# A change to a kernel

A Trainium2 kernel in raw Bass. Each change is traced through the code before it is run; then its result is given, and at the end why.

## The inputs

From the reference program:

~~~python
D_MODEL = 1024
BATCH = 1
SEQ = 256
DEPTH = 2
N_HEADS_MLA = 8
MLA_QK_NOPE = 64
MLA_QK_ROPE = 32
MLA_V = 64
MLA_Q_RANK = 768
MLA_KV_RANK = 256
MLA_QK = MLA_QK_NOPE + MLA_QK_ROPE
N_HEADS_SB = 8
SB_HEAD = 64
N_HEADS_MOBA = 8
MOBA_HEAD = 64
MOBA_BLOCK = 256
MOBA_TOPK = 3
MOBA_Q_CHUNK = 32
Q_BLOCK = 128
ROPE_THETA = 500000.0
PARTIAL_ROPE_DIM = MOBA_HEAD // 4
D_FF = 4 * D_MODEL
N_BRANCH = 3
EPS = 1e-6
NEG_INF = -1e30
W_MLA = N_HEADS_MLA * MLA_V
W_SB = N_HEADS_SB * SB_HEAD
W_MOBA = N_HEADS_MOBA * MOBA_HEAD
IN_SPLITS = (MLA_Q_RANK, MLA_KV_RANK, MLA_QK_ROPE, 3 * W_SB, 3 * W_MOBA, N_BRANCH * D_MODEL)
D_IN = sum(IN_SPLITS)
SPLIT_POINTS = [int(v) for v in np.cumsum(IN_SPLITS)[:-1]]
GRID_W = 64
CTX_LEN = 256
D_MIX = D_MODEL
W_F = D_MIX // 4
W_ATT = D_MIX // 4
W_CONV = D_MIX // 4
W_POOL = D_MIX // 4
HEAD_DIM = 64
N_HEADS = W_ATT // HEAD_DIM
N_KV_HEADS = N_HEADS // 2
GQA = N_HEADS // N_KV_HEADS
KV_DIM = N_KV_HEADS * HEAD_DIM
F_HEADS = 4
def setup_inputs(seed=0):
    out = dict(first_inputs(seed))
    for name, value in second_inputs(seed + 1).items():
        if name != "x":
            out[name + "_2"] = value
    return out
def setup_inputs(seed=0):
    import zlib
    import numpy as np
    out = dict(_drawn_inputs(seed))
    spreads = {}
    factors = {'norm1_g': 4.847,
     'q_norm_g': 8.0,
     'kv_norm_g': 8.0,
     'final_norm_g': 2.745,
     'ctx_2': 6.793,
     'b_mod_2': 2.819,
     'q_gain_2': 28.794,
     'k_gain_2': 29.594,
     'conv_b_2': 43.37,
     'pool_scale_2': 4.818}
    for name, (base, spread) in spreads.items():
        noise = np.random.default_rng([zlib.crc32(name.encode()), seed]).standard_normal(out[name].shape)
        drawn = base * np.exp(spread * noise) if base else spread * noise
        out[name] = __import__('jax').numpy.asarray(drawn.astype(out[name].dtype))
    for name, factor in factors.items():
        out[name] = (out[name] * factor).astype(out[name].dtype)
    return out
~~~

## The kernel

This version passes the check below. Parts that the changes do not touch are left out, as marked.

~~~python
from contextlib import ExitStack
import numpy as np
import concourse.bass as bass
from concourse import mybir
F32 = mybir.dt.float32
F32R = mybir.dt.float32r
BF16 = mybir.dt.bfloat16
I32 = mybir.dt.int32
ACT = mybir.ActivationFunctionType
ALU = mybir.AluOpType
AX_X = mybir.AxisListType.X
LN_EXP = "natural_log_exp_and_others"
P = 128
D = 1024
KT = D // P
S = 256
TT = S // P
DEPTH = 2
# ... lines 19 to 23 left out
CW = 256
RAW = 5
CHUNK_RING = 3
SPLIT = 2
SLOT = KT * CW
# ... lines 29 to 34 left out
MLA_SCALE = 1.0 / float(np.sqrt(QK))
HEAD_SCALE = 1.0 / 8.0
SBQ, SBK, SBV, QL, CKV, KPE = 0, 2, 4, 6, 9, 10
MBQ, MBK, MBV, UQ, UKV = 11, 13, 15, 17, 21
GB, WSB, GC, WMB, GA, WMLA, WOUT, FF = 22, 26, 28, 32, 34, 38, 40, 44
FF_ORDER = [("up", 0), ("up", 1), ("down", 0), ("up", 2), ("down", 1), ("up", 3), ("down", 2), ("down", 3)]
FF_STEPS = [(kind, q, c) for kind, q in FF_ORDER for c in range(4)]
N_CHUNKS = FF + len(FF_STEPS)
PAIR_STEP = [6, 8, 10, 12, 17, 19, 21, 23, 25, 27, 29, 31]
PAIR_LAG = 2
SB, MB, MLA = range(3)
N_NEXT = 8
# ... lines 47 to 49 left out
ADA_STEPS = (0, 1, 2, 3, 4, 6, 8, 9, 17, 18, 19, 20, 22, 23, 25, 26)
NEXT_STEPS = (29, 30, 31, 32, 33, 35, 36, 38)
MOD_STEPS = (0, 2, 4, 6, 9, 11, 13, 15, 18, 20, 22, 24)
UNIT_STEP = {("ada", n): j for n, j in enumerate(ADA_STEPS)}
UNIT_STEP.update({("next", n): j for n, j in enumerate(NEXT_STEPS)})
UNIT_STEP.update({("mod2", n): FF + j for n, j in enumerate(MOD_STEPS)})
UNITS = sorted(UNIT_STEP, key=UNIT_STEP.get)
def group_of(unit):
    kind, n = unit
    return ("mod2", n // 4) if kind == "mod2" else ("ada", 1 + n // 8) if kind == "ada" else ("next", 0)
GROUPS = list(dict.fromkeys(group_of(u) for u in UNITS))
# ... lines 61 to 67 stand in the diff
R_NEXT = R_MOD2 + N_MOD2
N_ROWS = R_NEXT + 2 * N_NEXT
GROUP_COLS = 16
def is_down(j):
    return j >= FF and FF_STEPS[j - FF][0] == "down"
def is_out(j):
    return WSB <= j < GC or WMB <= j < GA or WMLA <= j < WOUT
def units_of(j):
# ... lines 76 to 79 left out
    return 2 if is_out(j) else 1
RING = [sum(units_of(i) for i in range(j)) for j in range(N_CHUNKS + 1)]
DONE = [sum(max(1, units_of(i)) for i in range(j)) for j in range(N_CHUNKS + 1)]
# ... lines 83 to 85 left out
K_IDENT, K_ONES, K_TRI, K_BLK, K_PAST, K_NEG = (i * P for i in range(6))
# ... lines 87 to 118 left out
class Links:
    def __init__(self, engine, sem):
        self.engine, self.sem, self.n = engine, sem, 0
    def __call__(self, instruction):
        self.n += 1
        instruction.then_inc(self.sem, 1)
        self.engine.wait_ge(self.sem, self.n)
# ... lines 126 to 135 left out
class Memory:
# ... lines 137 to 142 left out
    def sem(self, name):
        s = self.stack.enter_context(self.nc.semaphore(f"{self.tag}_{name}"))
        self.sems.append(s)
# ... lines 146 to 156 left out
def start_program(nc, a, keep):
    with ExitStack() as stack:
# ... lines 159 to 161 left out
        ada = m.sb("ada", [P, N_NEXT, SLOT])
# ... lines 163 to 186 left out
        with nc.Block() as block:
            @block.sync
            def _(sp):
                sp.dma_start(k[:], a["consts1"]).then_inc(const_in, 16)
                sp.dma_start(x_tok[:], a["x"].rearrange("b (t p) d -> p (b t) d", p=P)).then_inc(x_in, 16)
                for v, src in enumerate((a["c"][0], a["c_2"][0], a["c_ctx_2"])):
                    sp.dma_start(c_rows[v * KT:(v + 1) * KT, :], src.rearrange("(k p) -> k p", p=P)).then_inc(c_in, 16)
                sp.dma_start(c_rows[3 * KT:3 * KT + 2 * N_NEXT, :],
                             a["b_ada"][0, 0:N_NEXT * CW].rearrange("(k p) -> k p", p=P)).then_inc(c_in, 16)
                sp.dma_start(pos_i[:], a["positions"]).then_inc(pos_in, 16)
                for g in range(N_NEXT):
                    sp.dma_start(ada[:, g], a["w_ada"][0, g * P:(g + 1) * P, 0:SLOT]).then_inc(ada_in[g], 16)
# ... lines 199 to 224 left out
            def _(act):
# ... lines 226 to 229 left out
                act.activation(c_exp[:], c_ps[:, 0:3 * KT], ACT.Exp, scale=-1.0).then_inc(c_expd, 1)
# ... lines 231 to 236 left out
                act.activation(half[:], ang[:], ACT.Sin, scale=0.5).then_inc(sin_ready, 1)
# ... lines 238 to 278 left out
def first_layers(nc, a, keep):
    with ExitStack() as stack:
        m = Memory(nc, stack, "first")
        raw = [m.sb(f"raw{i}", [P, SLOT]) for i in range(RAW)]
# ... lines 283 to 310 left out
        gate = m.sb("gate", [P, KT, S])
# ... lines 312 to 338 left out
        raw_in = [m.sem(f"raw_in{i}") for i in range(RAW + 1)]
        evacuated = [m.sem(f"evacuated{i}") for i in range(2)]
        hi_made, lo_made, half_used, unit_done = (m.sem(n) for n in ("hi_made", "lo_made", "half_used", "unit_done"))
        cols_turned, cols_ready, unit_summed, rows_copied, columns_done, group_kept, mod_read, mod2_kept = (
            m.sem(n) for n in ("cols_turned", "cols_ready", "unit_summed", "rows_copied", "columns_done", "group_kept",
# ... lines 344 to 349 left out
        scores_done, second_done, values_done = (m.sem(n) for n in ("scores_done", "second_done", "values_done"))
# ... lines 351 to 354 left out
        gate_ready, merge_added, merged_hi, merged_ready = (
            m.sem(n) for n in ("gate_ready", "merge_added", "merged_hi", "merged_ready"))
        ff_hi_made, ff_ready = m.sem("ff_hi_made"), m.sem("ff_ready")
        act_link, dve_link = m.sem("act_link"), m.sem("dve_link")
        k = keep.consts
        ident, ones = k[:, K_IDENT:K_IDENT + P], k[:, K_ONES:K_ONES + P]
        tri, past = k[:, K_TRI:K_TRI + P], k[:, K_PAST:K_PAST + P]
        eps_col = k[:, K_COL + COL_EPS:K_COL + COL_EPS + 1]
        one_col = k[:, K_ONES:K_ONES + 1]
# ... lines 364 to 378 stand in the diff
                around_moba = UNIT_STEP[kind, i] < MBQ or UNIT_STEP[kind, i] >= FF
                buffer = CHUNK_RING + UNITS.index((kind, i)) % (3 if around_moba else 2)
            place[kind, i] = buffer, len(came[buffer])
            before[kind, i] = came[buffer][-1] if came[buffer] else None
            came[buffer].append((kind, i))
        def shape_of(j):
            if j == KPE:
                return KT, QK
            if UQ <= j < UKV:
                return Q_RANK // P, 2 * QK
            if j == UKV:
                return KV_RANK // P, 1024
            if is_out(j):
                return 4, 512
            return KT, CW
        def source_of(j):
            if j < QL:
                return "w_in", 0, C_SB + j * CW
            if j < KPE:
                return "w_in", 0, C_QL + (j - QL) * CW
            if j == KPE:
                return "w_in", 0, C_KPE - HD
            if j < UQ:
                return "w_in", 0, C_MB + (j - MBQ) * CW
            if j < UKV:
                return "w_uq", 0, (j - UQ) * 2 * QK
            if j == UKV:
                return "w_ukv", 0, 0
            for name, first, gates in (("w_o_sb", WSB, 1), ("w_o_moba", WMB, 2), ("w_o_mla", WMLA, 0)):
                if first - 4 <= j < first:
                    return "w_in", 0, C_GATE + gates * D + (j - first + 4) * CW
                if first <= j < first + 2:
                    return name, 0, (j - first) * 512
            if j < FF:
                return "w_out", 0, (j - WOUT) * CW
            kind, q, c = FF_STEPS[j - FF]
            return ("w_ff1", 0, q * D + c * CW) if kind == "up" else ("w_ff2", q * D, c * CW)
        def view(t, j):
            nk, nc_ = shape_of(j)
            return t[:, 0:nk * nc_].rearrange("p (k c) -> p k c", k=nk)
        def half_columns(j, half):
            nk, nc_ = shape_of(j)
            n = nk // 2 * nc_
            return slice(half * n, half * n + n)
        def split_ahead(split, j, half):
            if j + SPLIT < N_CHUNKS:
# ... lines 425 to 428 left out
                    split(j + SPLIT, half)
        def landed(engine, item):
            buffer, n = place[item]
            engine.wait_ge(raw_in[buffer], 16 * (n + 1))
        def norms_before(j):
# ... lines 434 to 439 stand in the diff
            engine.wait_ge(evacuated[u % 2], u // 2 + 1)
        def pair_stage(j):
            return [(n, s) for s in (2, 1, 0) for n, at in enumerate(PAIR_STEP) if at + s * PAIR_LAG == j]
        def qkv(branch):
            return {SB: (sb_q, sb_k, sb_v), MB: (mb_q, mb_k, mb_v), MLA: (mla_q, mla_k, mla_v)}[branch]
# ... lines 445 to 452 left out
            t = {("mla", 0): keep.cos_mla, ("mla", 1): keep.sin_mla, ("mb", 0): keep.cos_mb,
                 ("mb", 1): keep.sin_mb}[kind, which]
            return t[lo:hi, :].rearrange("p (a t) -> p a t", a=1).broadcast_to([hi - lo, n, S])
        with nc.Fori(0, DEPTH) as layer:
            with nc.Block() as block:
# ... lines 458 to 489 stand in the diff
                            rows_in, 16)
# ... lines 491 to 498 stand in the diff
                        for t in range(nk):
                            if 2 * t in (0, nk):
                                pe.wait_ge(lo_made, 2 * j + 1 + (t > 0))
                            if first is not None:
                                pe.wait_ge(*first(t))
                            for n, (out, still, moving) in enumerate(outs):
# ... lines 505 to 508 left out
                                last = pe.matmul(out, still[1](t), moving[0](t), start=False,
                                                 stop=stop and t == nk - 1, skip_group_check=True)
                            if frees and 2 * t + 2 == nk:
                                last.then_inc(half_used, 1)
                        return last
                    def row_unit(unit):
                        kind, i = unit
                        members = GROUP_UNITS[group_of(unit)]
                        landed(pe, unit)
                        if unit == members[0]:
                            pe.wait_ge(group_kept, GROUPS.index(group_of(unit)))
                            pe.wait_ge(ssq_used, norms_before(UNIT_STEP[unit]))
                        w = raw[place[unit][0]]
                        if kind == "mod2":
# ... lines 523 to 525 left out
                        row_products(pe, rows_ps[:], keep.c_mod if kind == "mod2" else keep.c_ada, tiles,
                                     unit == members[0], unit == members[-1]).then_inc(unit_summed, 1)
                    def group_columns(n):
                        kind, i = GROUPS[n]
                        pe.wait_ge(rows_copied, n + 1)
                        sel = K_SEL + 4 if kind == "mod2" else K_SEL
# ... lines 532 to 540 left out
                    def latent_squares(norm):
                        lo, hi = (0, 6) if norm == NORM_Q else (6, 8)
                        for t in range(lo, hi, 2):
                            wait_evacuated(pe, RING[QL + t // 2])
# ... lines 545 to 549 left out
                    def scores(n):
                        branch, pair = n // 4, n % 4
                        q, kk, _ = qkv(branch)
                        if pair == 0:
                            for j in {SB: range(QL), MB: range(MBV, UQ), MLA: ()}[branch]:
                                wait_evacuated(pe, RING[j])
                            if branch == MB:
                                pe.wait_ge(rope_done, rope_no[MBV - 1] + 1)
                            if branch == MLA:
                                for e in range(6):
                                    wait_evacuated(pe, RING[UKV] + e)
# ... lines 561 to 600 left out
                    def values(n):
# ... lines 602 to 613 left out
                        last.then_inc(values_done, 1)
# ... lines 615 to 620 left out
                    def two(bank):
# ... lines 622 to 626 left out
                    def chunk(j):
# ... lines 628 to 638 left out
                        elif UQ <= j < UKV:
                            pe.wait_ge(lat_ready, 6)
                            by_features(j, two(bank_of(u))[0:QK], w, (lat_hi, lat_lo), 6, QK).then_inc(unit_done, 1)
# ... lines 642 to 664 left out
                        else:
# ... lines 666 to 670 left out
                            by_features(j, two(bank_of(u)), w, h, KT, first=first).then_inc(unit_done, 1)
# ... lines 672 to 690 left out
                def _(act):
                    link = Links(act, act_link)
                    def split(j, half):
# ... lines 694 to 700 left out
                        act.activation(w_hi[j % SPLIT][:, c], raw[j % CHUNK_RING][:, c], ACT.Copy).then_inc(
                            hi_made, 1)
                    def squares(norm):
                        for t in range(0, KT, 2):
                            if norm == NORM2:
                                wait_evacuated(act, RING[WOUT + t // 2])
                            act.activation(sq[:, t:t + 2, :], keep.x[:, t:t + 2, :], ACT.Square).then_inc(sq_ready, 1)
                    def rstd_start(norm, dim):
                        act.wait_ge(ssq_done, norm + 1)
                        link(act.activation(rstd[:], ssq, ACT.Ln, bias=eps_col, scale=1.0 / dim))
                        act.activation(rstd[:], rstd[:], ACT.Exp, scale=-0.5).then_inc(rstd_guess, 1)
                    def h_high(n):
                        for t in range(KT):
                            act.wait_ge(full_ready, 8 * n + t + 1)
                            shift = mod[:, 24 * n + t:24 * n + t + 1]
                            act.activation(h_hi[:, t, :], full[:, t, :], ACT.Identity, bias=shift).then_inc(
                                h_hi_made, 1)
                    def latent_high(norm):
                        lo, hi = (0, 6) if norm == NORM_Q else (6, 8)
                        act.wait_ge(lat_scaled, norm - NORM_Q + 1)
                        for t in range(lo, hi):
                            act.activation(lat_hi[:, t, :], lat[:, t, :], ACT.Copy,
                                           scale=cols[:, R_QN + t:R_QN + t + 1]).then_inc(lat_hi_made, 1)
                    def after_scores(n):
                        if n // 4 == SB:
# ... lines 726 to 731 left out
                            for i in range(2):
                                act.activation(z_soft[i], z_soft[i], ACT.Ln, bias=one_col).then_inc(z_ready, 1)
                        else:
                            for i in range(2):
                                act.wait_ge(max_ready, 2 * (n - 4) + i + 1)
                                act.activation(prob[i][:, 0:P], s_bank[i][:, 0:P], ACT.Exp, bias=nmax[:, i, 0:1],
                                               accum_out=psums[:, i, 0:1])
                                act.activation(prob[i][:, P:384], s_bank[i][:, P:384], ACT.Exp, bias=nmax[:, i, 1:2],
                                               accum_out=psums[:, i, 1:2]).then_inc(exp_ready, 1)
                    def after_second(n):
                        for i in range(2):
                            if n // 4 == SB:
                                act.wait_ge(arg_ready, 2 * n + i + 1)
                                act.activation(prob_t[i][:], prob_t[i][:], ACT.Exp).then_inc(arg_exp, 1)
# ... lines 746 to 748 left out
                    def after_values(n):
                        act.wait_ge(values_done, n + 1)
                        act.activation(o_hi[n // 4][:, n % 4, :], o_bank[:, 0:S], ACT.Copy).then_inc(o_hi_made, 1)
                    def evacuate(j):
                        if is_out(j) or WOUT <= j < FF or is_down(j):
                            return
                        for e in range(units_of(j)):
                            u = RING[j] + e
                            act.wait_ge(unit_done, DONE[j] + e + 1)
                            done, bank = evacuated[u % 2], dense[u % 2]
                            two = bank[:].rearrange("p (m t) -> p m t", m=2)
                            if j < SBV:
                                dst = (sb_q if j < SBK else sb_k)[:, 2 * (j % 2):2 * (j % 2) + 2, :]
                                act.activation(dst, two, ACT.Copy,
                                               scale=HEAD_SCALE if j < SBK else 1.0).then_inc(done, 1)
                            elif j in (SBV, SBV + 1, MBV, MBV + 1):
                                v, c = (sb_v, j - SBV) if j < QL else (mb_v, j - MBV)
                                act.activation(v[:, :, c * CW:(c + 1) * CW], two, ACT.Copy).then_inc(done, 1)
                            elif j == KPE:
                                act.activation(kpe[64:96, :], bank[64:96, 0:S], ACT.Copy).then_inc(done, 1)
                            elif j < KPE:
                                t = 2 * (j - QL)
                                act.activation(lat[:, t:t + 2, :], two, ACT.Copy)
                                act.activation(sq[:, t:t + 2, :], two, ACT.Square).then_inc(done, 1)
                            elif j < MBV:
                                act.activation(ropes[j][0], two, ACT.Copy,
                                               scale=HEAD_SCALE if j < MBK else 1.0).then_inc(done, 1)
                            elif j < UKV:
                                act.activation(mla_q[0:QK, 2 * (j - UQ):2 * (j - UQ) + 2, :], two[0:QK], ACT.Copy,
                                               scale=MLA_SCALE).then_inc(done, 1)
                            elif j == UKV and e < 4:
                                act.activation(mla_k[0:HD, 2 * e:2 * e + 2, :], two[0:HD], ACT.Copy).then_inc(done, 1)
                            elif j == UKV:
                                act.activation(mla_v[:, e - 4, :], bank[:], ACT.Copy).then_inc(done, 1)
                            elif j < WOUT:
# ... lines 784 to 790 stand in the diff
                                wait_evacuated(act, u)
                                if n >= 2:
                                    act.wait_ge(ff_ready, n - 1)
                                act.activation(relu_sq[n % 2], relu[n % 2], ACT.Square)
                                if c == 0 and q >= 2:
                                    act.wait_ge(unit_done, DONE[DOWN_END[q - 2]])
                                act.activation(ff_hi[q % 2][:, 2 * c:2 * c + 2, :], relu[n % 2],
                                               ACT.Square).then_inc(ff_hi_made, 1)
                    def copy_rows(n):
                        act.wait_ge(unit_summed, UNITS.index(GROUP_UNITS[GROUPS[n]][-1]) + 1)
                        if n:
                            act.wait_ge(columns_done, n)
                        act.activation(row_sums[:], rows_ps[:], ACT.Copy).then_inc(rows_copied, 1)
# ... lines 804 to 809 stand in the diff
                    for j in range(1, SPLIT):
                        for half in range(2):
                            split(j, half)
                    h_high(0)
                    for j in range(N_CHUNKS):
                        if j == FF:
                            squares(NORM2)
                            rstd_start(NORM2, D)
                            h_high(1)
                        for n, stage in pair_stage(j):
                            (after_scores, after_second, after_values)[stage](n)
                        for n in groups_at(j, 0):
                            copy_rows(n)
# ... lines 823 to 828 stand in the diff
                            if j == at + 1:
                                latent_high(NORM_Q + i)
                        if WMLA <= j < WOUT:
                            for e in range(2):
                                t = 4 * (j - WMLA) + 2 * e
                                act.wait_ge(merge_added, 4 + 2 * (j - WMLA) + e + 1)
# ... lines 835 to 837 left out
                def _(pool):
                    for j in range(N_CHUNKS):
# ... lines 840 to 845 left out
                        if j == SPREAD_STEP:
                            pool.wait_ge(values_done, 4)
# ... lines 848 to 851 left out
                        if WMB <= j < GA or WMLA <= j < WOUT:
                            for e in range(2):
                                t = 4 * (j % 2) + 2 * e
                                wait_evacuated(pool, RING[j] + e)
                                pool.tensor_tensor(merged[:, t:t + 2, :], merged[:, t:t + 2, :], gated[:, t:t + 2, :],
                                                   ALU.add).then_inc(merge_added, 1)
                @block.vector
                def _(dve):
                    link = Links(dve, dve_link)
                    def split(j, half):
                        dve.wait_ge(hi_made, 2 * j + half + 1)
                        c = half_columns(j, half)
                        dve.tensor_tensor(w_lo[j % SPLIT][:, c], raw[j % CHUNK_RING][:, c],
                                          w_hi[j % SPLIT][:, c].bitcast(F32), ALU.subtract).then_inc(lo_made, 1)
                    def keep_group(n):
                        kind, g = GROUPS[n]
                        dve.wait_ge(columns_done, n + 1)
                        if kind == "mod2":
                            dve.wait_ge(mod2_kept, 1)
                            picked = group_ps.rearrange("p (b h v) -> p h b v", b=4, h=2)
                            kept = keep.mod2[:, DEPTH - 1, 8 * g:8 * g + 8, :].rearrange("p (h b) v -> p h b v", h=2)
                            bias = cols[:, R_MOD2 + 8 * g:R_MOD2 + 8 * g + 8].rearrange("p (h b) -> p h b", h=2)
                            for v in range(2):
                                last = dve.tensor_tensor(kept[:, :, :, v], picked[:, :, :, v], bias, ALU.add)
# ... lines 876 to 881 left out
                    def rstd_end(norm, dim):
                        dve.wait_ge(rstd_guess, norm + 1)
                        dve.tensor_scalar(var[:], ssq, 1.0 / dim, EPS, ALU.mult, ALU.add).then_inc(ssq_used, 1)
# ... lines 885 to 892 left out
                    def norm_x(n, norm):
# ... lines 894 to 902 left out
                        else:
                            dve.wait_ge(group_kept, GROUPS.index(("ada", 2)) + 1)
# ... lines 905 to 934 left out
                    def rope(j):
                        t, lo, hi, kind, swap = ropes[j]
                        n, no = t.shape[1], rope_no[j]
                        wait_evacuated(dve, RING[j])
# ... lines 939 to 943 left out
                        dve.tensor_tensor(t, t, other, ALU.add).then_inc(rope_done, 1)
                        dve.wait_ge(rope_done, no + 1)
                    def after_scores(n):
                        if n // 4 == SB:
                            for i in range(2):
                                dve.wait_ge(z_ready, 2 * n + i + 1)
                                link(dve.scalar_tensor_tensor(out=prob[i][:], in0=s_bank[i][:, 0:384], scalar=0.0,
                                                              in1=z_soft[i], op0=ALU.max, op1=ALU.add))
# ... lines 952 to 959 left out
                        for i in range(2):
                            dve.wait_ge(exp_ready, 2 * (n - 4) + i + 1)
                            link(dve.reciprocal(rsum[:, i, :], psums[:, i, :]))
# ... lines 963 to 975 left out
                                              ALU.mult).then_inc(prob_t_ready, 1)
                    def after_values(n):
                        dve.wait_ge(o_hi_made, n + 1)
                        o = o_hi[n // 4][:, n % 4, :]
                        dve.tensor_tensor(o_lo[n // 4][:, n % 4, :], o_bank[:, 0:S], o.bitcast(F32),
                                          ALU.subtract).then_inc(o_ready, 1)
# ... lines 982 to 993 stand in the diff
                            for e in range(2):
                                t, u = 4 * (j % 2) + 2 * e, RING[j] + e
                                dve.wait_ge(unit_done, DONE[j] + e + 1)
                                if first == 2:
                                    dve.wait_ge(merge_added, t // 2 + 1)
                                dst = gated if first else merged
                                dve.tensor_tensor(dst[:, t:t + 2, :], gate[:, t:t + 2, :],
                                                  dense[u % 2][:].rearrange("p (m t) -> p m t", m=2),
                                                  ALU.mult).then_inc(evacuated[u % 2], 1)
                        elif WOUT <= j < FF:
                            u = RING[j]
                            dve.wait_ge(unit_done, DONE[j] + 1)
                            residual(2 * (j - WOUT), dense[u % 2], 16).then_inc(evacuated[u % 2], 1)
                        elif j in UP_NO:
# ... lines 1008 to 1012 left out
                        elif is_down(j) and FF_STEPS[j - FF][1] == 3:
# ... lines 1014 to 1016 left out
                    def residual(t, bank, gate_at):
                        for c in range(2):
                            last = dve.scalar_tensor_tensor(
                                out=keep.x[:, t + c, :], in0=bank[:, c * S:(c + 1) * S],
                                scalar=mod[:, gate_at + t + c:gate_at + t + c + 1], in1=keep.x[:, t + c, :],
                                op0=ALU.mult, op1=ALU.add)
                        return last
                    dve.tensor_copy(keep.mod2[:, 0], keep.mod2[:, 1]).then_inc(mod2_kept, 1)
# ... lines 1025 to 1028 left out
                    for j in range(N_CHUNKS):
# ... lines 1030 to 1035 left out
                        if j == WOUT:
                            dve.wait_ge(group_kept, GROUPS.index(("ada", 1)) + 1)
# ... lines 1038 to 1043 left out
                        if WMLA <= j < WOUT:
                            for e in range(2):
                                t = 4 * (j - WMLA) + 2 * e
                                dve.wait_ge(merged_hi, 2 * (j - WMLA) + e + 1)
# ... lines 1048 to 1088 left out
def second_start(nc, a, keep, keep2):
    with ExitStack() as stack:
# ... lines 1091 to 1104 left out
        with nc.Block() as block:
            @block.sync
            def _(sp):
                sp.dma_start(ctx_tok[:], a["ctx_2"].rearrange("b (t p) d -> p (b t) d", p=P)).then_inc(ctx_in, 16)
# ... lines 1109 to 1119 left out
                sp.dma_start(rows[n_rows - KT:n_rows, :], a["final_norm_g"].rearrange("(k p) -> k p", p=P)).then_inc(
                    rows_in, 16)
                sp.dma_start(keep2.consts[:], a["consts2"]).then_inc(const_in, 16)
                sp.wait_ge(const_in, 16)
            @block.tensor
            def _(pe):
# ... lines 1126 to 1137 left out
                pe.wait_ge(rows_in, 16 * (8 * DEPTH + 1))
                pe.transpose(cols_ps[:, 0:n_rows], rows[:], k[0:n_rows, K_IDENT:K_IDENT + n_rows]).then_inc(cols_turned, 1)
            @block.scalar
            def _(act):
# ... lines 1142 to 1147 left out
                act.activation(rstd[:], rstd[:], ACT.Exp, scale=-0.5).then_inc(rstd_guess, 1)
# ... lines 1149 to 1168 left out
    link(dve.scalar_tensor_tensor(out=var, in0=var, scalar=-0.5, in1=rstd, op0=ALU.mult, op1=ALU.mult))
    link(dve.tensor_tensor(var, var, rstd, ALU.mult))
    link(dve.scalar_tensor_tensor(out=rstd, in0=var, scalar=1.5, in1=rstd, op0=ALU.add, op1=ALU.mult))
def second_layer(nc, a, keep, keep2, l):
# ... lines 1173 to 1175 left out
    with ExitStack() as stack:
        m = Memory(nc, stack, f"second{l}")
        raw = [m.sb(f"raw{i}", [P, KT, W2]) for i in range(RAW2)]
# ... lines 1179 to 1215 left out
        raw_in = [m.sem(f"raw_in{i}") for i in range(RAW2)]
# ... lines 1217 to 1219 left out
        lo_made = [m.sem(f"lo_made{i}") for i in range(2)]
# ... lines 1221 to 1224 left out
        scores_done, second_done, values_done, max_ready, exp_ready, prob_ready, prob_t_ready, o_read = (
            m.sem(n) for n in ("scores_done", "second_done", "values_done", "max_ready", "exp_ready", "prob_ready",
# ... lines 1227 to 1234 left out
        one_col = k[:, K_ONES:K_ONES + 1]
# ... lines 1236 to 1252 left out
        def landed(engine, c):
            engine.wait_ge(raw_in[c % RAW2], 16 * (c // RAW2 + 1))
        def low_by_pool(c):
            return ctx_out or c % 2 == 1
        def wait_low(engine, c):
            engine.wait_ge(lo_made[c % 2], c // 2 + 1)
        def wait_evacuated(engine, n):
            engine.wait_ge(evacuated[n % 2], n // 2 + 1)
# ... lines 1261 to 1263 left out
        for n, (kind, j) in enumerate(steps):
# ... lines 1265 to 1285 left out
        with nc.Block() as block:
            @block.sync
            def _(sp):
                for c, i in enumerate(chunks):
                    if c >= RAW2:
                        wait_low(sp, c - RAW2)
                    if i < N_IN2:
                        src = a["w_in_2"][l, :, i * W2:(i + 1) * W2]
                    else:
                        src = a["w_out_2"][l, :, (i - N_IN2) * W2:(i - N_IN2 + 1) * W2]
                    sp.dma_start(raw[c % RAW2][:], src.rearrange("(k p) c -> p k c", p=P)).then_inc(
                        raw_in[c % RAW2], 16)
                    if c == RAW2:
                        sp.dma_start(wf[:], a["w_fourier_2"][l].rearrange("(k p) c -> p k c", p=P)).then_inc(
                            small_in, 16)
                        sp.wait_ge(blank, 1)
# ... lines 1302 to 1306 left out
            def _(pe):
# ... lines 1308 to 1342 left out
                def values(n):
# ... lines 1344 to 1346 left out
                    nk = 4 - 2 * s
# ... lines 1348 to 1353 left out
                    last.then_inc(values_done, 1)
                def unit(n):
# ... lines 1356 to 1433 left out
            def _(act):
                link = Links(act, act_link)
                def split(c):
# ... lines 1437 to 1439 left out
                    act.activation(w_hi[c % SPLIT][:], raw[c % RAW2][:], ACT.Copy).then_inc(hi_made, 1)
                def rstd_start(norm, dim, w):
# ... lines 1442 to 1444 left out
                    act.activation(r_, r_, ACT.Exp, scale=-0.5).then_inc(rstd_guess, 1)
# ... lines 1446 to 1461 left out
                def evacuate(n):
                    kind, j = steps[n]
                    bank, done = dense[n % 2], evacuated[n % 2]
# ... lines 1465 to 1469 left out
                    if name in ("q", "k"):
                        w = width(j)
                        act.activation(qk[:, j, 0:w], bank[:, 0:w], ACT.Copy, scale=HEAD_SCALE if name == "q" else 1.0)
                        act.activation(qk_sq[:, j, 0:w], bank[:, 0:w], ACT.Square).then_inc(done, 1)
                    elif name == "v":
                        act.activation(v[:], bank[:].rearrange("p (t c) -> p t c", t=4), ACT.Copy).then_inc(done, 1)
                    elif name in silu:
# ... lines 1477 to 1479 left out
                        act.activation(z, z, ACT.Ln, bias=one_col).then_inc(silu_soft, 1)
                    elif name == "up":
                        act.activation(up[:, 0:T // P, (j - 18) * P:(j - 17) * P],
                                       bank[:, 0:T].rearrange("p (t c) -> p t c", c=P), ACT.Copy).then_inc(done, 1)
                    elif name in ("uf", "cb", "cc"):
                        dst = {"uf": uf, "cb": cb, "cc": cc}[name]
                        act.activation(dst[:, j % 2, 0:T], bank[:, 0:T], ACT.Copy).then_inc(done, 1)
                    elif name == "pool_mean":
                        act.activation(dt[:, j, 0:T], bank[:, 0:T], ACT.Copy).then_inc(done, 1)
# ... lines 1489 to 1491 left out
                    elif name == "fourier_seq":
                        act.activation(yf[:, j, 0:T], bank[:, 0:T], ACT.Copy).then_inc(done, 1)
# ... lines 1494 to 1506 left out
                for n in range(2 * KT):
# ... lines 1508 to 1510 left out
                    if s == 0:
                        act.activation(h_hi[:, t, c], full[:, t, c], ACT.Identity, bias=mod[:, t, 0:1]).then_inc(
# ... lines 1513 to 1515 left out
                for n in range(len(steps)):
# ... lines 1517 to 1531 left out
                    if n in silu_no:
                        act.wait_ge(silu_log, silu_no[n] + 1)
                        z = silu[NAMES2[steps[n][1]]][:, steps[n][1] % 2, 0:T]
                        act.activation(z, z, ACT.Exp).then_inc(silu_exp, 1)
                    step_results(n)
            @block.gpsimd
            def _(pool):
                def split(c):
                    if low_by_pool(c):
                        pool.wait_ge(hi_made, c + 1)
                        pool.tensor_tensor(w_lo[c % SPLIT][:], raw[c % RAW2][:], w_hi[c % SPLIT][:].bitcast(F32),
                                           ALU.subtract).then_inc(lo_made[c % 2], 1)
# ... lines 1544 to 1549 left out
                for t in range(0, KT, 2):
# ... lines 1551 to 1553 left out
                    for i in (t, t + 1):
                        pool.tensor_scalar(full[:, i, S:2 * S], full[:, i, S:2 * S], amp[:, 1, i:i + 1], mod[:, i, 1:2],
                                           ALU.mult, ALU.add).then_inc(context_ready, 1)
# ... lines 1557 to 1564 left out
            def _(dve):
                link = Links(dve, dve_link)
                def split(c):
                    if not low_by_pool(c):
                        dve.wait_ge(hi_made, c + 1)
                        dve.tensor_tensor(w_lo[c % SPLIT][:], raw[c % RAW2][:], w_hi[c % SPLIT][:].bitcast(F32),
                                          ALU.subtract).then_inc(lo_made[c % 2], 1)
                def rstd_end(norm, dim, w):
                    dve.wait_ge(rstd_guess, norm + 1)
                    dve.tensor_scalar(var[:, 0:w], sums_bank[norm][:, 0:w], 1.0 / dim, EPS, ALU.mult, ALU.add).then_inc(ssq_used, 1)
# ... lines 1575 to 1579 left out
                def norm_x():
                    rstd_end(0, D, 2 * S)
                    for s in range(2):
                        dve.scalar_tensor_tensor(out=amp[:, s, :], in0=mod[:, 8:16, s], scalar=1.0,
                                                 in1=cols[:, R2_NORM:R2_NORM + KT], op0=ALU.add, op1=ALU.mult).then_inc(
# ... lines 1585 to 1644 left out
                def evacuate(n):
                    kind, j = steps[n]
                    bank, done = dense[n % 2], evacuated[n % 2]
# ... lines 1648 to 1726 left out
        self.mod2 = m.sb("mod2", [P, DEPTH, N_MOD2, 2])
# ... lines 1728 to 1793 left out
~~~

## The check

Each version is built for the chip and then run in the instruction-level simulator with its race detector on. The run must end, and the outputs must be finite and agree with the reference within bounds. A version can fail by a data race, a semaphore race, a deadlock, NaN or inf, wrong values, a read of memory that it has not written, or a refusal by the build. The simulator fills memory that was never written with NaN and refuses most reads of bytes that still belong to an earlier tile.

## Change 1, to the kernel above

~~~diff
--- before.py
+++ after.py
@@ -61,7 +61,6 @@
 GROUP_UNITS = {g: [u for u in UNITS if group_of(u) == g] for g in GROUPS}
 GROUP_END = {g: UNIT_STEP[GROUP_UNITS[g][-1]] for g in GROUPS}
 SELECT_LAG = 1
-SUM_AHEAD = 4
 LAT_STEP = (12, 15)
 SPREAD_STEP = 16
 R_ADA, R_N1, R_N2, R_QN, R_KVN, R_MOD2 = 0, 48, 56, 64, 70, 72
@@ -364,15 +363,8 @@
         def diagonal(t):
             return t.rearrange("p (b t) -> p b t", b=3)[:, 0:3:2, :]
         past2 = past.rearrange("p (a t) -> p a t", a=1).broadcast_to([P, 2, P])
-        stream = []
-        for j in range(N_CHUNKS + SUM_AHEAD):
-            if j < SUM_AHEAD:
-                stream.append(("chunk", j))
-            stream += [unit for unit in UNITS if UNIT_STEP[unit] == j - SUM_AHEAD]
-            if SUM_AHEAD <= j < N_CHUNKS:
-                stream.append(("chunk", j))
         place, before, came = {}, {}, [[] for _ in raw]
-        for kind, i in stream:
+        for kind, i in [("chunk", j) for j in range(N_CHUNKS)] + UNITS:
             if kind == "chunk":
                 buffer = i % CHUNK_RING
             else:
@@ -434,6 +426,27 @@
             return 1 + sum(j > at for at in LAT_STEP) + (j >= FF)
         def groups_before(j):
             return sum(GROUP_END[g] + SELECT_LAG < j for g in GROUPS)
+        def units_to_load(j):
+            if j < 0:
+                return [u for u in UNITS if before[u] is None and place[u][0] < RAW + 1 and u[0] == "ada"]
+            return [u for u in UNITS if before[u] is not None and j == max(
+                UNIT_STEP[before[u]], WMLA if place[u][0] == RAW and u[0] == "mod2" else 0)]
+        def load_unit(engine, unit, one):
+            kind, i = unit
+            buffer = place[unit][0]
+            if before[unit] is not None:
+                engine.wait_ge(unit_summed, UNITS.index(before[unit]) + 1)
+            if kind == "mod2":
+                if buffer == RAW:
+                    engine.wait_ge(values_done, 4 * MB + 4)
+                src = a["w_mod_2"][one, i % 4 * 2 * P:(i % 4 + 1) * 2 * P, i // 4 * D:(i // 4 + 1) * D]
+                dst = raw[buffer][:].rearrange("p (k c) -> p k c", k=2)
+            else:
+                group = group_of(unit)[1]
+                src = a["w_ada"][bass.ds(DEPTH - 1, 1) if kind == "next" else one,
+                                 i % 8 * P:(i % 8 + 1) * P, group * SLOT:(group + 1) * SLOT]
+                dst = raw[buffer][:].rearrange("p (k c) -> p k c", k=1)
+            engine.dma_start(dst, src.rearrange("a (k p) c -> p (a k) c", p=P)).then_inc(raw_in[buffer], 16)
         def groups_at(j, lag):
             return [n for n, g in enumerate(GROUPS) if GROUP_END[g] + lag == j]
         def wait_evacuated(engine, u):
@@ -458,32 +471,16 @@
                 @block.sync
                 def _(sp):
                     one = bass.ds(layer, 1)
-                    def load(kind, i):
-                        buffer, n = place[kind, i]
+                    def load(i):
+                        buffer, n = place["chunk", i]
                         if n:
-                            old, o = before[kind, i]
-                            if old == "chunk":
-                                sp.wait_ge(lo_made, 2 * o + 2)
-                            else:
-                                sp.wait_ge(unit_summed, UNITS.index((old, o)) + 1)
-                        if buffer == RAW and kind == "mod2":
-                            sp.wait_ge(values_done, 4 * MB + 4)
-                        if kind == "mod2":
-                            src = a["w_mod_2"][one, i % 4 * 2 * P:(i % 4 + 1) * 2 * P, i // 4 * D:(i // 4 + 1) * D]
-                            dst = raw[buffer][:].rearrange("p (k c) -> p k c", k=2)
-                        elif kind != "chunk":
-                            group = group_of((kind, i))[1]
-                            src = a["w_ada"][bass.ds(DEPTH - 1, 1) if kind == "next" else one,
-                                             i % 8 * P:(i % 8 + 1) * P, group * SLOT:(group + 1) * SLOT]
-                            dst = raw[buffer][:].rearrange("p (k c) -> p k c", k=1)
-                        else:
-                            name, r0, c0 = source_of(i)
-                            nk, ncol = shape_of(i)
-                            src = a[name][one, r0:r0 + nk * P, c0:c0 + ncol]
-                            dst = view(raw[buffer], i)
-                        sp.dma_start(dst, src.rearrange("a (k p) c -> p (a k) c", p=P)).then_inc(
+                            sp.wait_ge(lo_made, 2 * before["chunk", i][1] + 2)
+                        name, r0, c0 = source_of(i)
+                        nk, ncol = shape_of(i)
+                        src = a[name][one, r0:r0 + nk * P, c0:c0 + ncol]
+                        sp.dma_start(view(raw[buffer], i), src.rearrange("a (k p) c -> p (a k) c", p=P)).then_inc(
                             raw_in[buffer], 16)
-                    load(*stream[0])
+                    load(0)
                     for name, at, n in (("b_ada", R_ADA, 48), ("norm1_g", R_N1, 8), ("norm2_g", R_N2, 8),
                                         ("q_norm_g", R_QN, 6), ("kv_norm_g", R_KVN, 2), ("b_mod_2", R_MOD2, N_MOD2)):
                         sp.dma_start(rows[at:at + n, :], a[name][one].rearrange("a (k p) -> (a k) p", p=P)).then_inc(
@@ -491,8 +488,8 @@
                     sp.dma_start(rows[R_NEXT:R_NEXT + 2 * N_NEXT, :],
                                  a["b_ada"][DEPTH - 1, 0:N_NEXT * CW].rearrange("(k p) -> k p", p=P)).then_inc(
                                      rows_in, 16)
-                    for item in stream[1:]:
-                        load(*item)
+                    for i in range(1, N_CHUNKS):
+                        load(i)
                 @block.tensor
                 def _(pe):
                     def products(j, outs, nk, first=None, frees=True, start=True, stop=True):
@@ -784,7 +781,11 @@
                                 t = 2 * ((j - GB) % 6)
                                 if t == 0 and j > GB:
                                     wait_evacuated(act, RING[j] - 1)
-                                act.activation(gate[:, t:t + 2, :], two, ACT.Exp, scale=-1.0).then_inc(done, 1)
+                                g = gate[:, t:t + 2, :]
+                                act.activation(g, two, ACT.Exp, scale=-1.0).then_inc(done, 1)
+                                wait_evacuated(act, u)
+                                link(act.activation(g, g, ACT.Ln, bias=one_col))
+                                act.activation(g, g, ACT.Exp, scale=-1.0).then_inc(gate_ready, 1)
                             else:
                                 n, (_, q, c) = UP_NO[j], FF_STEPS[j - FF]
                                 act.activation(relu[n % 2], two, ACT.Relu).then_inc(done, 1)
@@ -804,6 +805,9 @@
                     squares(NORM1)
                     for half in range(2):
                         split(0, half)
+                    one = bass.ds(layer, 1)
+                    for unit in units_to_load(-1):
+                        load_unit(act, unit, one)
                     rstd_start(NORM1, D)
                     act.wait_ge(cols_turned, 1)
                     act.activation(cols[:], cols_ps, ACT.Copy).then_inc(cols_ready, 1)
@@ -823,6 +827,8 @@
                         split_ahead(split, j, 0)
                         evacuate(j)
                         split_ahead(split, j, 1)
+                        for unit in units_to_load(j):
+                            load_unit(act, unit, one)
                         for i, at in enumerate(LAT_STEP):
                             if j == at:
                                 rstd_start(NORM_Q + i, (Q_RANK, KV_RANK)[i])
@@ -982,12 +988,6 @@
                     def evacuate(j):
                         if j in ropes:
                             rope(j)
-                        elif GB <= j < WOUT and not is_out(j):
-                            t = 2 * ((j - GB) % 6)
-                            g = gate[:, t:t + 2, :]
-                            wait_evacuated(dve, RING[j])
-                            link(dve.tensor_scalar(g, g, 1.0, None, ALU.add))
-                            dve.reciprocal(g, g).then_inc(gate_ready, 1)
                         elif is_out(j):
                             first = {WSB: 0, WMB: 1, WMLA: 2}[j - j % 2]
                             dve.wait_ge(gate_ready, 4 * first + 4)
~~~

### Trace

1. The hunks in order.
 - `SUM_AHEAD` goes, and so does the interleaved `stream`. `place`/`before` are now built from all chunks followed by `UNITS`.
 - `units_to_load` and `load_unit` are added. They touch `raw[3..5]`, `raw_in[3..5]`, `unit_summed` and `values_done`.
 - The sync engine's `load` keeps chunks only (`raw[0..2]`, `lo_made`).
 - The scalar engine evaluates the gate with Exp, Ln, Exp on `gate` and increments `gate_ready`.
 - The scalar engine issues the unit DMAs, once before the loop and again at each `j`.
 - The vector engine loses its gate branch: add 1, reciprocal, `gate_ready`.

2. Does the new enumeration alter any slot? Chunk i takes buffer i % 3, and units take 3 + index % 3 or % 2. The two families never share a buffer. Within each family the order is unchanged, because `UNITS` is sorted by step and the old stream added units in step order. So chunk i has n = i // 3 and `before` = chunk i-3. Units 0..7 (steps 0,1,2,3,4,6,8,9) take buffers 3,4,5,3,4,5,3,4. Units 8..23 alternate 3,4, and units 24..35 run 3,4,5 again. `landed` therefore waits for the same counts as before. `raw_in` has RAW + 1 = 6 semaphores. The sixth member of `raw` is made in left-out lines, and the old `raw[buffer]` with buffer 5 indexed it too.

3. Chunk loads: `sp.wait_ge(lo_made, 2 * before["chunk", i][1] + 2)`.
 - i=0..2 do not wait.
 - i=3 waits for 2, both low halves of chunk 0.
 - i=40 waits for 2*37+2 = 76.
 - The last, i=75, waits for 146.

 The low half follows the high half by `dve.wait_ge(hi_made, 2 * j + half + 1)`, so both readers of the old chunk are finished. The wait matches the one that was removed.

4. Is every unit loaded exactly once?
 - `units_to_load(-1)` takes units with no predecessor and kind "ada", which are units 0, 1 and 2.
 - Every other unit has a unit as predecessor and gets one j. Unit 3 comes at j=0, unit 4 at 1, unit 5 at 2, unit 8 at 8 (after unit 6), unit 9 at 9.
 - Unit 24 follows unit 22, loaded at 36. Unit 25 follows unit 23, at 38.
 - Unit 26 uses buffer 5 after unit 5 (step 6), so max(6, WMLA=38) = 38.
 - Unit 35 (buffer 5, step 68) follows unit 32 at step FF+18 = 62.

 Each load step is below the unit's own step and below 76. None is missed or doubled.

5. Can a load overwrite data still in use? `engine.wait_ge(unit_summed, UNITS.index(before[unit]) + 1)` waits on an increment attached to the old unit's last product. The Trainium skill's tensor engine page has matmuls start and complete in program order, so all reads of that buffer are over. The earlier DMA had landed as well, because `landed(pe, unit)` precedes the products. At most one transfer is in flight per `raw_in[buffer]`, and only the scalar queue increments indices 3..5. No count can be filled by a mixture.

6. Buffer 5 appears to share bytes with MOBA data, since mod2 there waits for `values_done` >= 4*MB+4 = 8. What it overlaps is left out. The wait is carried over with the same value. The ada loads into buffer 5 (units 2 and 5) are consumed at steps 2 and 6, before MBQ = 11. The new issue point j=38 lies after values(7) at step 23+4 = 27.

7. Does blocking the scalar engine on `unit_summed` close a cycle? At j=0 it waits for unit 0 after its splits and `evacuate(0)`. Unit 0 needs `raw_in[3]`, issued before the loop. It also needs `ssq_used` >= `norms_before(0)` = 1, which the vector engine gives after `rstd_start(NORM1, D)`, likewise before the loop. At j=17 unit 8 needs `ssq_used` 3. The starts at 12 and 15 are behind, and `group_kept` >= 1 follows group 0, which ended at 9.

8. At j=44 unit 24 needs `ssq_used` 4, and the scalar engine runs `rstd_start(NORM2, D)` at the top of that step, before its load. At j=53 unit 28 needs `group_kept` 4, that is group 3, ended at step 50. Its rows are copied at 50, and the loop has passed there.

9. The tensor engine's main loop is left out, so its order within a step is not visible. `copy_rows`, however, already waits for the last row unit of step j (9, 26, 38, 50) ahead of `split_ahead` and `evacuate(j)`. At those steps, then, the row unit cannot need the scalar engine's later work of the same step. The new wait sits later still. At pair steps, `after_scores` and its fellows precede the load, so any product they supply is available. No printed line makes a row unit wait for something issued after the load. The suspicion is not sustained.

10. Operands of the new DMA: `one = bass.ds(layer, 1)` is built in the scalar body before its first use. Source and destination are the old ones. For mod2 that is 256 rows by 1024 columns into [128, 2, 1024], and for ada 128 by 2048 into [128, 1, 2048], both SLOT = 2048. The skill's DMA page lets plain copies go from the scalar queue by hardware descriptors. No cast is involved.

11. Gate arithmetic: e = exp(-x), then Ln(e + 1) with `one_col`, then exp(-that) = 1/(1+e). Exp and Ln share one table set, by the skill's ScalarE page.

12. Gate ordering: is the in-place chain separated? The first Exp increments `evacuated[u % 2]`, and `wait_evacuated(act, u)` waits for u // 2 + 1. That count needs unit u's own increment, because unit u+2 cannot refill the bank before u is evacuated. Ln passes through `link`, which waits for completion. The last Exp increments `gate_ready`. No same-engine read is left without a wait.

13. The removed vector block held the `wait_evacuated(dve, RING[j])` and the `gate_ready` increment. The consumer still waits `4 * first + 4`: 4, 8, 12. The scalar engine makes four per group (j=22..25, 28..31, 34..37), giving 12. Reuse of `gate` at j=28 waits for `RING[j] - 1`, the last vector read of the previous gate. That read is unchanged, so the new Exp and Ln on the same slices follow it.

14. Does the vector engine lose an order on which something else leaned? Its out-projection reads `gate` after `gate_ready` and the bank after `unit_done`, both printed. `gated` still waits for `merge_added`. Nothing printed relied on the deleted wait.

15. No fault stands. The riskiest new access is the scalar-queue DMA into `raw[3..5]`, closed by `engine.wait_ge(unit_summed, UNITS.index(before[unit]) + 1)`. The remaining doubt is the unseen tensor engine loop. The forecast is that the version passes.

Verdict before the run: it passes the check (chance of passing: 86 in 100).

### Result

The version passed the check. It also gave the right result on a Trainium2 chip.

## Why change 1 passed

A near version deadlocked:

~~~text
DeadlockException: Deadlock detected!
simulate(): machine quiescent with 18 timeline(s) still parked — deadlock:
  core 0 I-11779: parked on SemWait { wait: SyncWait { sync_type: semaphore, id: 137, ant_name: Some("first_lo_made"), wait_mode: sem_ge_imm, wait_value: Some(20), wait_reg: None }, receive_overhead_ns: 0 }
  core 0 I-11843: parked on SemWait { wait: SyncWait { sync_type: semaphore, id: 164, ant_name: Some("first_values_done"), wait_mode: sem_ge_imm, wait_value: Some(8), wait_reg: None }, receive_overhead_ns: 4 }
[cut]
~~~

From that version to this one:

~~~diff
--- before.py
+++ after.py
@@ -430,5 +430,6 @@
             if j < 0:
                 return [u for u in UNITS if before[u] is None and place[u][0] < RAW + 1 and u[0] == "ada"]
-            return [u for u in UNITS if before[u] is not None and UNIT_STEP[before[u]] == j]
+            return [u for u in UNITS if before[u] is not None and j == max(
+                UNIT_STEP[before[u]], WMLA if place[u][0] == RAW and u[0] == "mod2" else 0)]
         def load_unit(engine, unit, one):
             kind, i = unit
~~~

The easiest place to break is the first mod2 load into `raw[5]`. It is unit 26, whose predecessor in that buffer is unit 5 (step 6). `load_unit` makes the scalar engine run `engine.wait_ge(values_done, 4 * MB + 4)`, which is 8. That engine also makes the splits, exponentials and evacuations on which the values depend. `values(7)` falls at step 23 + 4 = 27, so a wait met after that step in the scalar loop cannot hold that work back. The line that keeps it right is `UNIT_STEP[before[u]], WMLA if place[u][0] == RAW and u[0] == "mod2" else 0`, with max(6, 38) = 38.

The near version chose `UNIT_STEP[before[u]] == j`, so the scalar engine stopped at j=6. The message shows a wait for 8 on `first_values_done`, likely this one. By then `split_ahead` had reached chunk 6 + 2 = 8, so `lo_made` could reach only 18. The other printed wait, for 20, is likely the sync queue's `2 * before["chunk", i][1] + 2` for chunk 12, whose buffer held chunk 9. Chunk 9 is never split, because the scalar engine is parked.

The rule comes from the code and the message: one engine's instruction stream is in order, so a wait may not precede that engine's own work that feeds it.

The trace in hindsight. Steps 4 and 6 decided it: max(6, WMLA=38) = 38, and 38 lies after `values(7)` at 27. Step 6, however, treats `values_done` as protection of shared bytes. Steps 7 to 9 test only the `unit_summed` wait for a cycle, and step 15 names the overwrite of `raw[3..5]` as the riskiest access. The danger that the near version's run shows, a scalar wait placed before its own feeding work, is closed by that number but not named for `values_done`.

Step 9's list "(9, 26, 38, 50)" is incomplete: groups also end at 59 and 68. Steps 6 and 9 rested on left-out lines, the overlap of buffer 5 and the tensor engine's loop. The result settles the doubt about that loop for the checked run.

To carry over. When DMA issue moves onto an engine that also computes, find for every wait carried along the loop step at which it is met, and check that this engine's own work feeding the awaited count stands before it in the stream.
